# A change to a kernel

A Trainium2 kernel in Tile. Each change is traced through the code before it is run; then its result is given, and at the end why.

## The inputs

From the reference program:

~~~python
D_MODEL = 2048
BATCH = 1
SEQ = 256
DEPTH = 2
HEAD_DIM = 128
BR_WIDTH = 1024
N_BRANCH = 3
ROPE_THETA = 500000.0
ROPE_DIM = HEAD_DIM // 4
Q_BLOCK = 128
EPS = 1e-6
NEG_INF = -1e30
FORCE_SCORE = 1e6
DIFF_HEADS = BR_WIDTH // (2 * HEAD_DIM)
DIFF_NORM_EPS = 1e-5
NSA_HEADS = BR_WIDTH // HEAD_DIM
NSA_GROUPS = 2
NSA_REP = NSA_HEADS // NSA_GROUPS
CMP_LEN = 32
CMP_STRIDE = 16
SLC_LEN = 64
SLC_TOPK = 16
WINDOW = 512
SLC_Q_CHUNK = 64
SB_HEADS = BR_WIDTH // HEAD_DIM
NSA_KV = NSA_GROUPS * HEAD_DIM
IN_SPLITS = (
    2 * DIFF_HEADS * HEAD_DIM, 2 * DIFF_HEADS * HEAD_DIM, BR_WIDTH, BR_WIDTH,
    BR_WIDTH, NSA_KV, NSA_KV, NSA_KV, NSA_KV, NSA_KV, NSA_KV, 3 * NSA_HEADS, BR_WIDTH,
    BR_WIDTH, BR_WIDTH, BR_WIDTH, BR_WIDTH,
    N_BRANCH * D_MODEL,
)
N_IN = sum(IN_SPLITS)
kernel_name = "hybrid_diff_nsa_stickbreak_block"
_drawn_inputs = setup_inputs
def setup_inputs(seed: int = 0) -> dict:
    key = jax.random.key(seed)
    ks = jax.random.split(key, 20)
    f32 = jnp.float32
    def nrm(k, shape, s):
        return jax.random.normal(k, shape, f32) * s
    D = D_MODEL
    return {
        "x": nrm(ks[0], (BATCH, SEQ, D), 1.0),
        "c": nrm(ks[1], (BATCH, D), 1.0),
        "norm_pre_g": 1.0 + nrm(ks[2], (DEPTH, D), 0.05),
        "norm_post_g": 1.0 + nrm(ks[3], (DEPTH, D), 0.05),
        "w_ada": nrm(ks[4], (DEPTH, D, 3 * D), 0.5 * D ** -0.5),
        "b_ada": nrm(ks[5], (DEPTH, 3 * D), 0.01),
        "w_in": nrm(ks[6], (DEPTH, D, N_IN), D ** -0.5),
        "lambda_q1": nrm(ks[7], (DEPTH, HEAD_DIM), 0.1),
        "lambda_k1": nrm(ks[8], (DEPTH, HEAD_DIM), 0.1),
        "lambda_q2": nrm(ks[9], (DEPTH, HEAD_DIM), 0.1),
        "lambda_k2": nrm(ks[10], (DEPTH, HEAD_DIM), 0.1),
        "diff_norm_g": 1.0 + nrm(ks[11], (DEPTH, 2 * HEAD_DIM), 0.05),
        "cmp_pe_k": nrm(ks[12], (DEPTH, CMP_LEN, HEAD_DIM), 0.02),
        "cmp_w1_k": nrm(ks[13], (DEPTH, CMP_LEN * HEAD_DIM, HEAD_DIM), (CMP_LEN * HEAD_DIM) ** -0.5),
        "cmp_w2_k": nrm(ks[14], (DEPTH, HEAD_DIM, HEAD_DIM), HEAD_DIM ** -0.5),
        "cmp_pe_v": nrm(ks[15], (DEPTH, CMP_LEN, HEAD_DIM), 0.02),
        "cmp_w1_v": nrm(ks[16], (DEPTH, CMP_LEN * HEAD_DIM, HEAD_DIM), (CMP_LEN * HEAD_DIM) ** -0.5),
        "cmp_w2_v": nrm(ks[17], (DEPTH, HEAD_DIM, HEAD_DIM), HEAD_DIM ** -0.5),
        "w_branch": nrm(ks[18], (DEPTH, N_BRANCH, BR_WIDTH, D), BR_WIDTH ** -0.5),
        "w_out": nrm(ks[19], (DEPTH, D, D), D ** -0.5),
    }
def setup_inputs(seed=0):
    import zlib
    import numpy as np
    out = dict(_drawn_inputs(seed))
    spreads = {}
    factors = {'norm_post_g': 2.705,
     'b_ada': 3.169,
     'lambda_k1': 8.0,
     'lambda_q2': 3.947,
     'diff_norm_g': 3.988,
     'cmp_pe_k': 64.0,
     'cmp_pe_v': 32.617,
     'cmp_w1_k': 2.947,
     'cmp_w2_k': 2.901}
    for name, (base, spread) in spreads.items():
        noise = np.random.default_rng([zlib.crc32(name.encode()), seed]).standard_normal(out[name].shape)
        drawn = base * np.exp(spread * noise) if base else spread * noise
        out[name] = __import__('jax').numpy.asarray(drawn.astype(out[name].dtype))
    for name, factor in factors.items():
        out[name] = (out[name] * factor).astype(out[name].dtype)
    return out
~~~

## The kernel

This version passes the check below. Parts that the changes do not touch are left out, as marked.

~~~python
import math
from contextlib import ExitStack
import numpy as np
import concourse.bacc as bacc
import concourse.bass as bass
import concourse.tile as tile
from concourse import mybir
from concourse.masks import make_identity
F32 = mybir.dt.float32
F32R = mybir.dt.float32r
AF = mybir.ActivationFunctionType
OP = mybir.AluOpType
AX = mybir.AxisListType
P = 128
D = 2048
KD = D // P
S = 256
NT = S // P
DEPTH = 2
HD = 128
BW = 1024
KB = BW // P
# ... lines 23 to 30 left out
NW = 512
C_AQ, C_AK, C_AV, C_AZ = 0, 1024, 2048, 3072
C_NQ, C_NKV, C_NG, C_NZ = 4096, 5120, 6656, 6680
C_SQ, C_SK, C_SV, C_SZ = 7704, 8728, 9752, 10776
C_MG = 11800
# ... lines 36 to 66 left out
def body(ctx, tc, a, out):
# ... lines 68 to 70 left out
    wp = ep(tc.tile_pool(name="wp", bufs=1))
    big = ep(tc.tile_pool(name="big", bufs=1))
# ... lines 73 to 75 left out
    ps_mm = ep(tc.tile_pool(name="ps_mm", bufs=4, space=bass.MemoryType.PSUM))
    ps_at = ep(tc.tile_pool(name="ps_at", bufs=4, space=bass.MemoryType.PSUM))
    ep(tc.manual_schedule())
    def pbank():
        return ps_at.tile([P, NW], F32, tag="at", name="pbank")
    def mbank():
        return ps_mm.tile([P, NW], F32, tag="mm", name="mbank")
    def raw_tile():
        return wp.tile([P, 2 * NW], F32, tag="raw", name="raw", bufs=RAW_BUFS)
    def pj():
        return att.tile([P, NT, NW], F32, tag="pj", name="pj", bufs=5)
    def qk_tile():
        return att.tile([P, 4, S], F32, tag="qkT", name="qkT", bufs=3)
    def wk(n):
        return att.tile([P, NW], F32, tag="w", name="wk", bufs=WK_BUFS)[:, 0:n]
# ... lines 91 to 94 left out
    xs = big.tile([P, NT, D], F32, tag="mg", name="xs", bufs=1)
# ... lines 96 to 131 left out
    def vectors(l):
        n0, n1 = 64, 96
        pb = pbank()
# ... lines 135 to 140 left out
        if l == 0:
# ... lines 142 to 144 left out
            nc.vector.tensor_scalar(cT, th, 0.5, None, op0=OP.mult)
    def madd(acc, w, k, first):
        if first:
            nc.vector.tensor_scalar(acc, w, cT[:, k:k + 1], None, op0=OP.mult)
        else:
            nc.vector.scalar_tensor_tensor(acc, w, cT[:, k:k + 1], acc, op0=OP.mult, op1=OP.add)
    def colsum(pb, i, accs):
        for n, acc in enumerate(accs):
            nc.tensor.matmul(pb[:, i:i + 1], acc, ones[:, 0:1], start=(n == 0), stop=(n == len(accs) - 1))
    def finish_cols(l, third, dst, src, k0, n):
        vc = vcol[l]
        o = (V_BS, V_BC)[third] + k0
        nc.vector.tensor_add(dst[:, k0:k0 + n], src, vc[:, o:o + n])
        if third == 1:
            nc.vector.tensor_mul(dst[:, k0:k0 + n], dst[:, k0:k0 + n], vc[:, V_PG + k0:V_PG + k0 + n])
    def mod_cols(l):
        return [sm.tile([P, KD], F32, tag=f"col{l}{i}", name="col", bufs=1) for i in range(2)]
    def rms_rstd(ss, n, width, eps):
        ms = sm.tile([P, 8], F32, tag="ms", name="ms")
        nc.vector.tensor_scalar(ms[:, 0:n], ss, 1.0 / width, eps, op0=OP.mult, op1=OP.add)
# ... lines 165 to 167 left out
    def split(src, n, eng=None):
        wh = wp.tile([P, 2, NW], F32R, tag="wh", name="wh", bufs=4)
        wl = wp.tile([P, 2, NW], F32R, tag="wl", name="wl", bufs=4)
        nc.scalar.copy(wh[:, :, 0:n], src)
        (eng or nc.vector).tensor_tensor(wl[:, :, 0:n], src, wh[:, :, 0:n].bitcast(F32), op=OP.subtract)
        return wh, wl
    def mm3(o, hi, lo, wh, wl, first, last):
        nc.tensor.matmul(o, hi, wh, start=first, stop=False)
        nc.tensor.matmul(o, hi, wl, start=False, stop=False)
        nc.tensor.matmul(o, lo, wh, start=False, stop=last)
    class Sched:
        def __init__(self):
            self.tick_n = 0
            self.urgent = []
            self.lane = []
            self.last = {}
            self.bg = []
            self.bg_rate = 0.0
            self.bg_acc = 0.0
            self.width = 3
            self.gap = 2
        def add(self, g):
            self.lane.append(g)
            return g
# ... lines 192 to 199 left out
        def tick(self):
            self.tick_n += 1
            if self.urgent:
                self.urgent.pop(0)()
# ... lines 204 to 210 left out
        def step_bg(self):
            try:
                next(self.bg[0])
            except StopIteration:
                self.bg.pop(0)
                if self.bg:
                    self.step_bg()
        def flush_urgent(self):
            while self.urgent:
                self.urgent.pop(0)()
        def finish(self, gs):
            while any(g in self.lane for g in gs):
                for g in self.lane[:self.width]:
                    self.tick_n += 1
                    self.step(g)
        def flush_bg(self):
            while self.bg:
# ... lines 228 to 238 stand in the diff
            if i < n:
                j, h = halves[i]
                r = raw_tile().rearrange("p (k n) -> p k n", k=2)
                nc.sync.dma_start(r[:, :, 0:j.w], j.w_rows[:, 2 * h:2 * h + 2, j.c0:j.c0 + j.w])
                raws[i] = r
        def cast(i):
            if i < n:
                j, h = halves[i]
                casts[i] = split(raws.pop(i)[:, :, 0:j.w], j.w)
                load(i + RAW_AHEAD)
        for i in range(RAW_AHEAD):
            load(i)
        cast(0)
        pre()
        for i in range(1, L_CAST):
            cast(i)
# ... lines 255 to 261 stand in the diff
            sc.tick()
            wh, wl = casts.pop(i)
            w = j.w
            for t in range(NT):
# ... lines 266 to 272 stand in the diff
        c0 = third * D + j * NW
        wv = a["w_ada"][l].rearrange("(k p) n -> p k n", p=P)
        nu = KD // 2
        acc = big.tile([P, NW], F32, tag="acc", name="acc", bufs=1)
        def load(u):
            w = raw_tile().rearrange("p (k n) -> p k n", k=2)
            nc.sync.dma_start(w, wv[:, 2 * u:2 * u + 2, c0:c0 + NW])
            return w
        nxt = load(0)
        yield
        for u in range(nu):
            w = nxt
            if u + 1 < nu:
                nxt = load(u + 1)
            for k in range(2):
                madd(acc, w[:, k], 2 * u + k, u == 0 and k == 0)
            yield
        done(acc)
        yield
    def bg_cols(l):
        cols = mod_cols(l)
        def done(acc, third, j):
            pb = pbank()
            for i in range(4):
                colsum(pb, i, [acc[:, i * P:(i + 1) * P]])
            finish_cols(l, third, cols[third], pb[:, 0:4], 4 * j, 4)
        for third in range(2):
# ... lines 300 to 308 stand in the diff
            pgb = wk(NW)
            nc.sync.dma_start(pgb, a["norm_post_g"][l:l + 1, sl].to_broadcast((P, NW)))
            pb = pbank()
            nc.tensor.matmul(pb, ones, acc, start=True, stop=True)
            nc.vector.tensor_add(gp[:, sl], pb, gb)
# ... lines 314 to 320 stand in the diff
        return rms_rstd(ss, 1, D, EPS)
    def norm_x(xs, t, ssx):
        H = D // 2
        for j in range(2):
            sq = raw_tile()
            nc.scalar.activation(sq, xs[:, t, j * H:(j + 1) * H], AF.Square, accum_out=ssx[:, 2 * t + j:2 * t + j + 1])
        rstd = x_rstd(ssx, t)
        for j in range(2):
            nc.vector.tensor_scalar(xs[:, t, j * H:(j + 1) * H], xs[:, t, j * H:(j + 1) * H], rstd[:, 0:1], None,
                                    op0=OP.mult)
    def h_chunks(xn, k2, hh, hl, shift, scale):
        pb = pbank()
        for j in range(2):
            for t in range(NT):
                nc.tensor.transpose(pb[:, (2 * j + t) * P:(2 * j + t + 1) * P],
                                    xn[:, t, (2 * k2 + j) * P:(2 * k2 + j + 1) * P], ident)
        hf = wk(NW)
        for j in range(2):
            k = 2 * k2 + j
            sl = slice(j * S, (j + 1) * S)
            if j == 0:
                nc.vector.tensor_scalar(hf[:, sl], pb[:, sl], scale[:, k:k + 1], shift[:, k:k + 1],
                                        op0=OP.mult, op1=OP.add)
            else:
                nc.scalar.activation(hf[:, sl], pb[:, sl], AF.Identity, scale=scale[:, k:k + 1],
                                     bias=shift[:, k:k + 1])
        dh = hh[:, 2 * k2:2 * k2 + 2].rearrange("p k s -> p (k s)")
        dl = hl[:, 2 * k2:2 * k2 + 2].rearrange("p k s -> p (k s)")
        nc.scalar.copy(dh, hf)
        nc.vector.tensor_sub(dl, hf, dh.bitcast(F32))
    def evac(ps, dst, c0=0, w=NW):
        def f():
            for t in range(NT):
                nc.scalar.copy(dst[:, t, 0:w], ps[t][:, c0:c0 + w])
        return f
    def gate_evac(ps, dst, off, w, src_off=0):
        ths = []
        def f():
            for t in range(NT):
                th = wk(NW)
                nc.scalar.activation(th[:, 0:w], ps[t][:, src_off:src_off + w], AF.Tanh, scale=0.5)
                ths.append(th)
        def g():
            for t in range(NT):
                src = ps[t][:, src_off:src_off + w]
                nc.vector.scalar_tensor_tensor(dst[:, t, off:off + w], ths[t][:, 0:w], 1.0, src,
                                               op0=OP.add, op1=OP.mult)
        return [f, g]
    def rope(x, nh):
        for t in range(NT):
            v = x[:, t].rearrange("p (h d) -> p h d", d=HD)[:, 0:nh, 0:ROPE_DIM]
            sw = v.rearrange("p h (two f) -> p h two f", two=2)[:, :, ::-1, :]
            c = cosT[:, t].unsqueeze(1).to_broadcast((P, nh, ROPE_DIM))
            s = sinT[:, t].rearrange("p (two f) -> p two f", two=2).unsqueeze(1).to_broadcast((P, nh, 2, 16))
            tmp = sm.tile([P, 4, ROPE_DIM], F32, tag="ropet", name="ropet", bufs=2)
            nc.vector.tensor_mul(tmp[:, 0:nh].rearrange("p h (two f) -> p h two f", two=2), sw, s)
            nc.vector.tensor_mul(v, v, c)
            nc.vector.tensor_add(v, v, tmp[:, 0:nh])
    def post_T(x, nh, key, st):
        if nh:
            rope(x, nh)
            yield
        dst = st[key] = qk_tile()
        for t in range(NT):
            pb = pbank()
            for j in range(4):
                nc.tensor.transpose(pb[:, j * P:(j + 1) * P], x[:, t, j * P:(j + 1) * P], ident)
            nc.scalar.copy(dst[:, :, t * P:(t + 1) * P], pb.rearrange("p (j q) -> p j q", j=4))
            if t == NT - 1:
                st["ok"].add(key)
            yield
# ... lines 392 to 394 left out
    def y_tiles():
        yh = big.tile([P, 4, S], F32R, tag="yh", name="yh", bufs=2)
        yl = big.tile([P, 4, S], F32R, tag="yl", name="yl", bufs=2)
        return yh, yl
    def y_split(dh, dl, src):
        nc.scalar.mul(dh, src, 0.5)
        nc.vector.scalar_tensor_tensor(dl, src, 0.5, dh.bitcast(F32), op0=OP.mult, op1=OP.subtract)
# ... lines 402 to 419 left out
        for c, (lo, hi) in enumerate(((0, 128), (128, 256), (256, 512), (512, 768))):
# ... lines 421 to 424 left out
        pb = pbank()
# ... lines 426 to 430 left out
    def diff_head(hh, st, hf, zg, neglam, yt):
# ... lines 432 to 478 left out
        pb = pbank()
# ... lines 480 to 485 left out
    def stick_head(r, st, hf, yt):
        yield from need(st, f"cq{hf}", f"ck{hf}")
        qT, kT, v, zs = (st[f"c{n}{hf}"] for n in "qkvz")
        pb = pbank()
        nc.tensor.matmul(pb[:, 0:128], qT[:, r, 0:128], kT[:, r, 0:128], start=True, stop=True)
        nc.tensor.matmul(pb[:, 128:384], qT[:, r, 128:256], kT[:, r, 0:256], start=True, stop=True)
        sg = wk(384)
        nc.scalar.activation(sg, pb[:, 0:384], AF.Tanh, scale=0.5 * SCALE)
        yield
        nc.vector.scalar_tensor_tensor(sg, sg, 1.0, halfm, op0=OP.add, op1=OP.mult)
        un = wk(384)
        nc.vector.tensor_scalar(un, sg, -1.0, 1.0, op0=OP.mult, op1=OP.add)
        ib = wk(386)
        nc.gpsimd.memset(ib[:, 128:129], 1.0)
        nc.gpsimd.memset(ib[:, 385:386], 1.0)
        for (u0, w, i0) in ((0, 128, 0), (128, 256, 129)):
            u = un[:, u0:u0 + w][:, ::-1]
            on = ones[:, 0:1].to_broadcast((P, w))
            nc.vector.tensor_tensor_scan(ib[:, i0:i0 + w][:, ::-1], u, on, 1.0, op0=OP.mult, op1=OP.mult)
        for (u0, w, i0) in ((0, 128, 0), (128, 256, 129)):
            nc.vector.tensor_mul(sg[:, u0:u0 + w], sg[:, u0:u0 + w], ib[:, i0 + 1:i0 + w + 1])
        yield
        aT = transpose_to(sg, 3)
        yield
        po = pbank()
        vr = v[:, :, r * P:(r + 1) * P]
        nc.tensor.matmul(po[:, 0:128], aT[:, 0:128], vr[:, 0], start=True, stop=True)
        nc.tensor.matmul(po[:, 128:256], aT[:, 128:256], vr[:, 0], start=True, stop=False)
        nc.tensor.matmul(po[:, 128:256], aT[:, 256:384], vr[:, 1], start=False, stop=True)
        y = wk(256)
        nc.vector.tensor_mul(y.rearrange("p (t d) -> p t d", t=2), po[:, 0:256].rearrange("p (t d) -> p t d", t=2),
                             zs[:, :, r * P:(r + 1) * P])
        yield
        pb = pbank()
        for t in range(NT):
            nc.tensor.transpose(pb[:, t * P:(t + 1) * P], y[:, t * P:(t + 1) * P], ident)
        y_split(yt[0][:, r], yt[1][:, r], pb[:, 0:S])
    def compress(l, srcT, pe0, w1, w2, out):
        w2t = att.tile([P, P], F32, tag="w2t", name="w2t", bufs=2)
        nc.sync.dma_start(w2t, a[w2][l])
        wv = a[w1][l].rearrange("(c p) n -> p c n", p=P)
# ... lines 527 to 567 left out
    def nsa_post_kv(kv, st, b):
        rope(kv, 2)
        yield
        if b == 0:
            st["kwsT"] = qk_tile().rearrange("p (g b) s -> p g b s", g=2)
        kwsT = st["kwsT"]
        for t in range(NT):
            pb = pbank()
            for g in range(2):
                nc.tensor.transpose(pb[:, g * P:(g + 1) * P], kv[:, t, g * P:(g + 1) * P], ident)
            nc.scalar.copy(kwsT[:, :, b, t * P:(t + 1) * P],
                           pb[:, 0:2 * P].rearrange("p (g q) -> p g q", g=2))
        st["ok"].add(f"kw{b}")
        yield
    def nsa_cmp(g, st, po):
# ... lines 583 to 611 left out
        nc.vector.tensor_tensor(ecf, ecf, mx.unsqueeze(2).to_broadcast((P, 8, N_CMP)), op=OP.subtract)
# ... lines 613 to 616 left out
        nc.vector.tensor_reduce(sums, ecf, axis=AX.X, op=OP.add)
# ... lines 618 to 622 left out
        nc.vector.tensor_tensor(ecf, ecf, rc.unsqueeze(2).to_broadcast((P, 8, N_CMP)), op=OP.mult)
        for t in range(NT):
            nc.vector.tensor_mul(pc_pad[:, t, :, 0:N_CMP], ec[:, t],
                                 c01[:, t, 0:N_CMP].unsqueeze(1).to_broadcast((P, 4, N_CMP)))
# ... lines 627 to 629 left out
        for t in range(NT):
            po.append(pbank())
# ... lines 632 to 634 left out
    def nsa_head(g, r, st, po):
# ... lines 636 to 651 left out
        for c, (lo, hi) in enumerate([(0, 128), (128, 256), (256, 512), (512, 768)]):
            nc.vector.tensor_scalar(e[:, lo:hi], e[:, lo:hi], gr[:, c:c + 1], None, op0=OP.mult)
# ... lines 654 to 659 left out
        rs = slice(r * P, (r + 1) * P)
# ... lines 661 to 668 left out
    def nsa_out(po, st, g, yt, heads):
        while any(h in sc.lane for h in heads) or f"bzr{g}" not in st:
# ... lines 671 to 673 left out
        for t in range(NT):
            y = wk(NW)
            nc.vector.tensor_mul(y, po[t], zs[:, t])
            ys.append(y)
        yield
        for t in range(NT):
            pb = pbank()
            for j in range(4):
                nc.tensor.transpose(pb[:, j * P:(j + 1) * P], ys[t][:, j * P:(j + 1) * P], ident)
            tsl = slice(t * P, (t + 1) * P)
            y_split(yt[0][:, :, tsl], yt[1][:, :, tsl], pb.rearrange("p (j q) -> p j q", j=4))
            yield
    def lam_scalar(l):
        lt = vcol[l][:, V_LQ:V_LQ + 4]
        lp = sm.tile([P, 2], F32, tag="lp", name="lp", bufs=2)
        nc.vector.tensor_mul(lp, lt[:, 0:2], lt[:, 2:4])
        pb = pbank()
        nc.tensor.matmul(pb[:, 0:2], ones, lp, start=True, stop=True)
        le = sm.tile([P, 2], F32, tag="le", name="le", bufs=2)
        nc.scalar.activation(le, pb[:, 0:2], AF.Exp)
        li = 0.8 - 0.6 * math.exp(-0.3 * l)
        nl = sm.tile([P, 1], F32, tag="neglam", name="neglam", bufs=2)
        nc.vector.tensor_sub(nl, le[:, 1:2], le[:, 0:1])
        nc.vector.tensor_scalar(nl, nl, -li, None, op0=OP.add)
        dg = sm.tile([P, 2 * HD], F32, tag="dg", name="dg", bufs=DEPTH)
# ... lines 699 to 767 stand in the diff
        started = {}
        def begin():
            st["hh"] = big.tile([P, KD, S], F32R, tag="hh", name="hh", bufs=1)
            st["hl"] = big.tile([P, KD, S], F32R, tag="hl", name="hl", bufs=1)
            if l > 0:
                for k2 in range(KD // 2):
# ... lines 774 to 780 stand in the diff
        def h_act(k, t):
            tsl = slice(t * P, (t + 1) * P)
# ... lines 783 to 789 stand in the diff
                before = begin
            jobs.append(Job(w_in, c0, KD, w, h_act, before, done))
        jobs_begun = []
# ... lines 793 to 817 stand in the diff
        def merged_T(j):
            if j == 0:
                st["mh"] = big.tile([P, KD, S], F32R, tag="hh", name="mh", bufs=1)
                st["ml"] = big.tile([P, KD, S], F32R, tag="hl", name="ml", bufs=1)
            for k2 in (2 * j, 2 * j + 1):
                yield
                pb = pbank()
                for i in range(2):
                    for t in range(NT):
                        nc.tensor.transpose(pb[:, (2 * i + t) * P:(2 * i + t + 1) * P],
                                            st["merged"][:, t, (2 * k2 + i) * P:(2 * k2 + i + 1) * P], ident)
                dh = st["mh"][:, 2 * k2:2 * k2 + 2].rearrange("p k s -> p (k s)")
                dl = st["ml"][:, 2 * k2:2 * k2 + 2].rearrange("p k s -> p (k s)")
                y_split(dh, dl, pb)
        def branch_merge(br, yts, tasks):
# ... lines 833 to 839 stand in the diff
                        nc.scalar.activation(sg[:, t], ps[t], AF.Tanh, scale=0.5)
                sc.urgent.append(f)
            def y_done(ps, j):
                def f():
# ... lines 844 to 853 stand in the diff
                sc.urgent.append(f)
# ... lines 855 to 904 stand in the diff
            def chain():
                yield from need(st, "kcT")
                dst = st["kcT"]
                yield from compress(l, dst[:, 0:2], V_LQ + 32, "cmp_w1_k", "cmp_w2_k", st["bk"])
                yield from nsa_kcmp(st["bk"], kcmpT)
# ... lines 910 to 916 stand in the diff
            x = pj()
            v = att.tile([P, NT, 2 * P], F32, tag="vkv", name="vkv", bufs=2)
            st["vsw"].append(v)
            ek, ev = evac(ps, x, 0, 2 * P), evac(ps, v, 2 * P, 2 * P)
# ... lines 921 to 928 stand in the diff
        def launch_b(g):
            yt = y_tiles()
            st[f"yb{g}"] = yt
            po = []
            cm = sc.add(nsa_cmp(g, st, po))
            heads = [sc.add(nsa_head(g, r, st, po)) for r in range(4)]
            fin = sc.add(nsa_out(po, st, g, yt, [cm] + heads))
            st[f"tb{g}"] = [cm] + heads + [fin]
        w1 = (NGATE + NW) // 2
        def gz1(ps):
            gs = sm.tile([P, NT, NGATE], F32, tag="gs", name="gs", bufs=1)
            st["gs"] = gs
            st["bz0"] = pj()
            def f():
                for t in range(NT):
                    nc.scalar.activation(gs[:, t], ps[t][:, 0:NGATE], AF.Tanh, scale=0.5)
                nc.vector.tensor_scalar(gs, gs, 0.5, 0.5, op0=OP.mult, op1=OP.add)
            sc.urgent.append(f)
            sc.urgent.extend(gate_evac(ps, st["bz0"], 0, w1 - NGATE, NGATE))
        def gz2(ps):
            sc.urgent.extend(gate_evac(ps, st["bz0"], w1 - NGATE, w1))
            sc.urgent.append(lambda: (st.update(bzr0=1), launch_b(0)))
        proj_T(C_NQ, "bq0", 4)
        hjob(C_NG, gz1, w1)
# ... lines 953 to 959 stand in the diff
                    sc.flush_urgent()
                sc.finish([st["tm"][k // 4]])
            tsl = slice(t * P, (t + 1) * P)
            return st["mh"][:, k, tsl], st["ml"][:, k, tsl]
        def wout_before():
            sc.flush_bg()
            st["ssq"] = sm.tile([P, NT, D // NW], F32, tag="ssq", name="ssq", bufs=1)
            st["xo"] = []
            for t in range(NT):
                for j in range(2):
                    x = pj().rearrange("p t n -> p (t n)")
                    nc.sync.dma_start(x, x_dram[l][t][:, j * 1024:(j + 1) * 1024])
                    st["xo"].append(x)
        def o_done(ps, j):
            def f():
                if j == 0:
                    st["oo"] = big.tile([P, NT, D], F32, tag="mg", name="oo", bufs=1)
                sl = slice(j * NW, (j + 1) * NW)
                for t in range(NT):
                    nc.scalar.activation(st["oo"][:, t, sl], ps[t], AF.Square, accum_out=st["ssq"][:, t, j:j + 1])
                    nc.vector.tensor_mul(st["oo"][:, t, sl], ps[t], st["gp"][:, sl])
            sc.urgent.append(f)
        wo = a["w_out"][l].rearrange("(k p) n -> p k n", p=P)
        for j in range(D // NW):
            jobs.append(Job(wo, j * NW, KD, NW, m_act, wout_before if j == 0 else None,
                            lambda ps, j=j: o_done(ps, j)))
        def end():
            sc.flush_urgent()
            oo = st["oo"]
            rs = []
            for t in range(NT):
                ss = sm.tile([P, 1], F32, tag="sso", name="sso")
                nc.vector.tensor_reduce(ss, st["ssq"][:, t], axis=AX.X, op=OP.add)
                rstd = rms_rstd(ss, 1, D, EPS)
                rs.append(rstd)
            H = D // 2
            ssx = sm.tile([P, 2 * NT], F32, tag="ssx", name="ssx", bufs=1)
            for t in range(NT):
                for j in range(2):
                    sl = slice(j * H, (j + 1) * H)
                    nc.vector.scalar_tensor_tensor(oo[:, t, sl], oo[:, t, sl], rs[t][:, 0:1], st["xo"][2 * t + j],
                                                   op0=OP.mult, op1=OP.add)
                    nc.sync.dma_start(x_dram[l + 1][t][:, sl], oo[:, t, sl])
                    if l + 1 < DEPTH:
                        sq = raw_tile()
                        nc.scalar.activation(sq, oo[:, t, sl], AF.Square, accum_out=ssx[:, 2 * t + j:2 * t + j + 1])
            if l + 1 < DEPTH:
                for t in range(NT):
                    rstd = x_rstd(ssx, t)
                    for j in range(2):
                        v = oo[:, t, j * H:(j + 1) * H]
                        if t == 0:
                            nc.vector.tensor_scalar(v, v, rstd[:, 0:1], None, op0=OP.mult)
                        else:
                            nc.scalar.mul(v, v, rstd[:, 0:1])
            S_["xs"] = oo
            if l + 1 < DEPTH:
                S_["mcols"] = S_["ncols"]
        return pre, begin_rest, end
    S_ = {"mcols": mod_cols(0)}
    jobs = []
    pre0, rest0, end0 = layer(0, S_, jobs)
    ends = [end0]
    for l in range(1, DEPTH):
        n0 = len(jobs)
        _, _, e = layer(l, S_, jobs)
        b, prev_end = jobs[n0].before, ends[-1]
        jobs[n0].before = lambda b=b, prev_end=prev_end: (prev_end(), b())
        ends.append(e)
    def pre():
        pre0()
        nc.sync.dma_start(con, a["consts"])
        S_["lam"] = {}
        sc.lane.insert(0, misc())
# ... lines 1034 to 1057 left out
~~~

## The check

Each version is built for the chip and then run in the instruction-level simulator with its race detector on. The run must end, and the outputs must be finite and agree with the reference within bounds. A version can fail by a data race, a semaphore race, a deadlock, NaN or inf, wrong values, a read of memory that it has not written, or a refusal by the build. The simulator fills memory that was never written with NaN and refuses most reads of bytes that still belong to an earlier tile. Tile gives a tile its slot at its first write; tiles of one tag take their slots in the order in which the code first writes them, while other ready work may be reordered; a deadlock over slots is found when the kernel is built.

## Change 1, to the kernel above

~~~diff
--- before.py
+++ after.py
@@ -228,11 +228,11 @@
                 self.step_bg()
     sc = Sched()
     class Job:
-        def __init__(self, w_rows, c0, nk, w, act, before=None, done=None):
+        def __init__(self, w_rows, c0, nk, w, act, before=None, done=None, k0=0):
             self.w_rows, self.c0, self.nk, self.w, self.act = w_rows, c0, nk, w, act
-            self.before, self.done = before, done
+            self.before, self.done, self.k0 = before, done, k0
     def run_jobs(jobs, pre):
-        halves = [(j, h) for j in jobs for h in range(j.nk // 2)]
+        halves = [(j, h) for j in jobs for h in range(j.k0 // 2, j.nk // 2)]
         n = len(halves)
         raws, casts = {}, {}
         def load(i):
@@ -255,7 +255,7 @@
         for i in range(n):
             j, h = halves[i]
             cast(i + L_CAST)
-            if h == 0:
+            if 2 * h == j.k0:
                 if j.before is not None:
                     j.before()
                 j.ps = [mbank() for _ in range(NT)]
@@ -266,7 +266,7 @@
                 for kk in range(2):
                     k = 2 * h + kk
                     hi, lo = j.act(k, t)
-                    mm3(j.ps[t][:, 0:w], hi, lo, wh[:, kk, 0:w], wl[:, kk, 0:w], k == 0, k == j.nk - 1)
+                    mm3(j.ps[t][:, 0:w], hi, lo, wh[:, kk, 0:w], wl[:, kk, 0:w], k == j.k0, k == j.nk - 1)
             if h == j.nk // 2 - 1:
                 j.done(j.ps)
     def ada_steps(l, third, j, done):
@@ -300,9 +300,11 @@
             for j in range(D // NW):
                 sc.bg.append(ada_steps(l, third, j, lambda acc, third=third, j=j: done(acc, third, j)))
         return cols
-    def bg_gate(l):
-        gp = big.tile([P, D], F32, tag="gp", name="gp", bufs=1)
+    def bg_gate(l, st):
         def done(acc, j):
+            if j == 0:
+                st["gp"] = big.tile([P, D], F32, tag="gp", name="gp", bufs=1)
+            gp = st["gp"]
             sl = slice(j * NW, (j + 1) * NW)
             gb = wk(NW)
             nc.sync.dma_start(gb, a["b_ada"][l:l + 1, 2 * D + j * NW:2 * D + (j + 1) * NW].to_broadcast((P, NW)))
@@ -314,7 +316,6 @@
             nc.vector.tensor_mul(gp[:, sl], gp[:, sl], pgb)
         for j in range(D // NW):
             sc.bg.append(ada_steps(l, 2, j, lambda acc, j=j: done(acc, j)))
-        return gp
     def x_rstd(ssx, t):
         ss = sm.tile([P, 1], F32, tag="ssn", name="ssn")
         nc.vector.tensor_add(ss, ssx[:, 2 * t:2 * t + 1], ssx[:, 2 * t + 1:2 * t + 2])
@@ -699,69 +700,95 @@
         nc.sync.dma_start(dg, a["diff_norm_g"][l:l + 1, :].to_broadcast((P, 2 * HD)))
         nc.vector.tensor_scalar(dg, dg, 1.0 - li, None, op0=OP.mult)
         return nl, dg
-    def start_layer0(hh, hl, w_in, cols, mcols):
-        ps = [[mbank() for _ in range(NT)] for _ in range(2)]
-        ps.append([pbank() for _ in range(NT)])
+    def start_layer0(hh, hl, w_in, cols, parts, plan, mcols):
         wv = a["w_ada"][0].rearrange("(k p) n -> p k n", p=P)
         CW = 2 * P
         NP = KD // 2
-        seq = [(k2, u) for k2 in range(NP) for u in range(NP + len(cols))]
-        raws = {}
+        seq = []
+        done_k = [0] * len(cols)
+        for p in range(NP):
+            ws = [(i, k) for i, ks in plan[p] for k in ks]
+            assert all(k < p for _, k in ws)
+            for u in range(NP):
+                seq.append(("a", p, u))
+                lo, hi = u * len(ws) // NP, (u + 1) * len(ws) // NP
+                seq.extend(("w",) + x for x in ws[lo:hi])
+        ends = {(i, ks[-1]) for pl in plan for i, ks in pl}
+        begins = {(i, ks[0]) for pl in plan for i, ks in pl}
+        raws, banks, accs = {}, {}, {}
+        events = {}
         state = [0]
-        def ada_load(dst, k2, u):
-            v = dst.rearrange("p (k h n) -> p k h n", k=2, h=2)
-            for h in range(2):
-                c0 = h * D + k2 * CW
-                nc.sync.dma_start(v[:, :, h], wv[:, 2 * u:2 * u + 2, c0:c0 + CW])
-            return dst.rearrange("p (k n) -> p k n", k=2)
         def load_next():
-            if state[0] < len(seq):
-                k2, u = seq[state[0]]
-                if u < NP:
-                    raws[k2, u] = ada_load(raw_tile(), k2, u)
+            n = state[0]
+            if n < len(seq):
+                kind, x, y = seq[n]
+                r = raw_tile()
+                if kind == "a":
+                    v = r.rearrange("p (k h n) -> p k h n", k=2, h=2)
+                    for h in range(2):
+                        c0 = h * D + x * CW
+                        nc.sync.dma_start(v[:, :, h], wv[:, 2 * y:2 * y + 2, c0:c0 + CW])
                 else:
-                    r = raw_tile().rearrange("p (k n) -> p k n", k=2)
-                    c0 = cols[u - NP]
-                    nc.sync.dma_start(r, w_in[:, 2 * k2:2 * k2 + 2, c0:c0 + NW])
-                    raws[k2, u] = r
+                    c0 = cols[x]
+                    nc.sync.dma_start(r.rearrange("p (k n) -> p k n", k=2),
+                                      w_in[:, 2 * y:2 * y + 2, c0:c0 + NW])
+                raws[n] = r.rearrange("p (k n) -> p k n", k=2)
                 state[0] += 1
-        def take(k2, u):
-            return raws.pop((k2, u))
-        def matmuls(k2, wts):
-            for i, (wh, wl) in enumerate(wts):
+        def at(s, f):
+            events.setdefault(s, []).append(f)
+        def colsums(p):
+            pb = pbank()
+            for i in range(4):
+                colsum(pb, i, [acc[:, i * P:(i + 1) * P] for acc in accs[p]])
+            for third in range(2):
+                finish_cols(0, third, mcols[third], pb[:, 2 * third:2 * third + 2], 2 * p, 2)
+            h_chunks(xs, p, hh, hl, mcols[0], mcols[1])
+        def matmuls(i, k2, wh, wl):
+            if (i, k2) in begins:
+                banks[i] = [mbank() for _ in range(NT)]
+            for t in range(NT):
+                tsl = slice(t * P, (t + 1) * P)
                 for kk in range(2):
                     k = 2 * k2 + kk
-                    for t in range(NT):
-                        tsl = slice(t * P, (t + 1) * P)
-                        mm3(ps[i][t], hh[:, k, tsl], hl[:, k, tsl], wh[:, kk], wl[:, kk], k == 0, k == KD - 1)
+                    mm3(banks[i][t], hh[:, k, tsl], hl[:, k, tsl], wh[:, kk], wl[:, kk],
+                        (i, k2) in begins and kk == 0, (i, k2) in ends and kk == 1)
+        def spill(i):
+            first = done_k[i] == 0
+            done_k[i] = 1
+            for t in range(NT):
+                if first:
+                    nc.scalar.copy(parts[i][:, t], banks[i][t])
+                else:
+                    nc.vector.tensor_add(parts[i][:, t], parts[i][:, t], banks[i][t])
         for _ in range(RAW_BUFS - 1):
             load_next()
         vectors(0)
         ssx = sm.tile([P, 2 * NT], F32, tag="ssx", name="ssx", bufs=1)
         for t in range(NT):
             norm_x(xs, t, ssx)
-        prev = None
-        for k2 in range(NP):
-            accs = [wk(NW), wk(NW)]
-            for u in range(NP):
-                w = take(k2, u)
+        def run_events(n):
+            for f in events.pop(n, ()):
+                f()
+        for n, (kind, x, y) in enumerate(seq):
+            w = raws.pop(n)
+            if kind == "a":
+                if y == 0:
+                    accs[x] = [wk(NW), wk(NW)]
                 for k in range(2):
-                    madd(accs[k], w[:, k], 2 * u + k, u == 0)
-                load_next()
-            if prev is not None:
-                matmuls(*prev)
-            wts = []
-            for i in range(len(cols)):
-                wts.append(split(take(k2, NP + i), NW, nc.gpsimd))
-                load_next()
-            pb = pbank()
-            for i in range(4):
-                colsum(pb, i, [acc[:, i * P:(i + 1) * P] for acc in accs])
-            for third in range(2):
-                finish_cols(0, third, mcols[third], pb[:, 2 * third:2 * third + 2], 2 * k2, 2)
-            h_chunks(xs, k2, hh, hl, mcols[0], mcols[1])
-            prev = (k2, wts)
-        return ps, lambda: matmuls(*prev)
+                    madd(accs[x][k], w[:, k], 2 * y + k, y == 0)
+                if y == NP - 1:
+                    at(n + 1, lambda p=x: colsums(p))
+            else:
+                wh, wl = split(w, NW, nc.gpsimd)
+                at(n + 3, lambda i=x, k=y, wh=wh, wl=wl: matmuls(i, k, wh, wl))
+                if (x, y) in ends:
+                    at(n + 4, lambda i=x: spill(i))
+            load_next()
+            run_events(n)
+        def rest():
+            for n in sorted(events):
+                run_events(n)
+        return rest
     def layer(l, S_, jobs):
         w_in = a["w_in"][l].rearrange("(k p) n -> p k n", p=P)
         st = {"tm": [], "ok": set()}
@@ -774,7 +801,7 @@
                     h_chunks(S_["xs"], k2, st["hh"], st["hl"], *S_["mcols"])
                 begin_rest()
         def begin_rest():
-            st["gp"] = bg_gate(l)
+            bg_gate(l, st)
             if l + 1 < DEPTH:
                 S_["ncols"] = bg_cols(l + 1)
             sc.bg_rate = 0.42 if l + 1 < DEPTH else 0.16
@@ -783,7 +810,14 @@
             return st["hh"][:, k, tsl], st["hl"][:, k, tsl]
         def hjob(c0, done, w=NW, before=None):
             if c0 in started:
-                done(started[c0])
+                pt, k0 = started[c0]
+                def tail(ps):
+                    def f():
+                        for t in range(NT):
+                            nc.vector.tensor_add(pt[:, t], pt[:, t], ps[t])
+                    sc.urgent.insert(0, f)
+                    done([pt[:, t] for t in range(NT)], pt)
+                jobs.append(Job(w_in, c0, KD, w, h_act, before, tail, k0))
                 return
             if l > 0 and not jobs_begun:
                 jobs_begun.append(1)
@@ -793,25 +827,40 @@
         pre = None
         if l == 0:
             begin()
-            first = (C_AQ, C_AK, C_AV)
-            banks, pre = start_layer0(st["hh"], st["hl"], w_in, first, S_["mcols"])
-            started.update(zip(first, banks))
+            first = [C_MG + j * NW for j in range(4)] + [C_AQ, C_AK, C_AV, C_AZ]
+            gpv = big.tile([P, D], F32, tag="gp", name="gpv", bufs=1).rearrange("p (j t n) -> p j t n", j=2, t=NT)
+            qv = qk_tile().rearrange("p j s -> p (j s)").rearrange("p (t n) -> p t n", t=NT)
+            parts = [gpv[:, 0], gpv[:, 1], qv] + [pj() for _ in range(5)]
+            lo, hi = range(4), range(4, 8)
+            plan = [[]] + [[(i, ks) for i in ts] for ts, ks in (
+                (lo, [0]), (hi, [0, 1]), (lo, [1, 2]), (hi, [2, 3]), (lo, [3, 4]), (hi, [4, 5]), (lo, [5, 6]))]
+            pre = start_layer0(st["hh"], st["hl"], w_in, first, parts, plan, S_["mcols"])
+            for i, c0 in enumerate(first):
+                started[c0] = parts[i], (14 if i < 4 else 12)
         def proj_T(c0, key, nh, post=None):
-            def done(ps):
-                x = pj()
-                sc.urgent.append(evac(ps, x))
-                sc.add(post_T(x, nh, key, st))
-                if post is not None:
-                    post()
+            def done(ps, x=None):
+                e = None
+                if x is None:
+                    x = pj()
+                    e = evac(ps, x)
+                def f():
+                    if e is not None:
+                        e()
+                    sc.add(post_T(x, nh, key, st))
+                    if post is not None:
+                        post()
+                sc.urgent.append(f)
             hjob(c0, done)
         def proj_v(c0, key):
-            def done(ps):
-                st[key] = pj()
-                sc.urgent.append(evac(ps, st[key]))
+            def done(ps, x=None):
+                if x is None:
+                    x = pj()
+                    sc.urgent.append(evac(ps, x))
+                st[key] = x
             hjob(c0, done)
         def proj_z(c0, key, post):
-            def done(ps):
-                st[key] = pj()
+            def done(ps, x=None):
+                st[key] = pj() if x is None else x
                 sc.urgent.extend(gate_evac(ps, st[key], 0, NW))
                 sc.urgent.append(post)
             hjob(c0, done)
@@ -833,7 +882,12 @@
             wb = a["w_branch"][l, br].rearrange("(k p) n -> p k n", p=P)
             sigs = {}
             def m_done(ps, j):
-                sg = pj()
+                if br == 0:
+                    if "merged" not in st:
+                        st["merged"] = big.tile([P, NT, D], F32, tag="mg", name="merged", bufs=1)
+                    sg = st["merged"][:, :, j * NW:(j + 1) * NW]
+                else:
+                    sg = pj()
                 sigs[j] = sg
                 def f():
                     for t in range(NT):
@@ -844,10 +898,8 @@
                     sg = sigs[j]
                     for t in range(NT):
                         dst = st["merged"][:, t, j * NW:(j + 1) * NW]
-                        if br == 0:
-                            nc.vector.scalar_tensor_tensor(dst, sg[:, t], 1.0, ps[t], op0=OP.add, op1=OP.mult)
-                        else:
-                            nc.vector.scalar_tensor_tensor(sg[:, t], sg[:, t], 1.0, ps[t], op0=OP.add, op1=OP.mult)
+                        nc.vector.scalar_tensor_tensor(sg[:, t], sg[:, t], 1.0, ps[t], op0=OP.add, op1=OP.mult)
+                        if br != 0:
                             nc.gpsimd.tensor_tensor(dst, dst, sg[:, t], op=OP.add)
                     if br == 1:
                         st["tm"].append(sc.add(merged_T(j)))
@@ -855,50 +907,57 @@
             def y_before():
                 sc.flush_urgent()
                 sc.finish([g for key in tasks for g in st[key]])
-                if "merged" not in st:
-                    st["merged"] = big.tile([P, NT, D], F32, tag="mg", name="merged", bufs=1)
             def y_act(k, t):
                 yh, yl = st[yts[k // 4]]
                 tsl = slice(t * P, (t + 1) * P)
                 return yh[:, k % 4, tsl], yl[:, k % 4, tsl]
-            for j in range(D // NW):
-                hjob(C_MG + br * D + j * NW, lambda ps, j=j: m_done(ps, j))
-            for j in range(D // NW):
-                jobs.append(Job(wb, j * NW, KB, NW, y_act, y_before if j == 0 else None,
-                                lambda ps, j=j: y_done(ps, j)))
-        for hf in range(2):
+            def m_jobs():
+                for j in range(D // NW):
+                    hjob(C_MG + br * D + j * NW, lambda ps, x=None, j=j: m_done(ps, j))
+            def y_jobs():
+                for j in range(D // NW):
+                    jobs.append(Job(wb, j * NW, KB, NW, y_act, y_before if j == 0 else None,
+                                    lambda ps, j=j: y_done(ps, j)))
+            return m_jobs, y_jobs
+        def launch_a(hf):
+            z = st[f"az{hf}"]
+            for t in range(NT):
+                zv = z[:, t].rearrange("p (h d) -> p h d", h=2)
+                nc.gpsimd.tensor_tensor(zv, zv, S_["lam"][l][1].unsqueeze(1).to_broadcast((P, 2, 2 * HD)),
+                                        op=OP.mult)
+            yt = y_tiles()
+            st[f"ya{hf}"] = yt
+            st[f"ta{hf}"] = [sc.add(diff_head(i, st, hf, z, S_["lam"][l][0], yt)) for i in range(2)]
+        def launch_c(hf):
+            yt = y_tiles()
+            st[f"yc{hf}"] = yt
+            st[f"tc{hf}"] = [sc.add(stick_head(i, st, hf, yt)) for i in range(4)]
+        def proj_a(hf):
             o = hf * NW
-            def launch_a(hf=hf):
-                z = st[f"az{hf}"]
-                for t in range(NT):
-                    zv = z[:, t].rearrange("p (h d) -> p h d", h=2)
-                    nc.gpsimd.tensor_tensor(zv, zv, S_["lam"][l][1].unsqueeze(1).to_broadcast((P, 2, 2 * HD)),
-                                            op=OP.mult)
-                yt = y_tiles()
-                st[f"ya{hf}"] = yt
-                st[f"ta{hf}"] = [sc.add(diff_head(i, st, hf, z, S_["lam"][l][0], yt))
-                                 for i in range(2)]
             proj_T(C_AQ + o, f"aq{hf}", 4)
             proj_T(C_AK + o, f"ak{hf}", 4)
             proj_v(C_AV + o, f"av{hf}")
-            proj_z(C_AZ + o, f"az{hf}", launch_a)
-        branch_merge(0, ["ya0", "ya1"], ["ta0", "ta1"])
-        for hf in range(2):
-            o = hf * NW
-            def launch_c(hf=hf):
-                yt = y_tiles()
-                st[f"yc{hf}"] = yt
-                st[f"tc{hf}"] = [sc.add(stick_head(i, st, hf, yt))
-                                 for i in range(4)]
-            proj_T(C_SQ + o, f"cq{hf}", 0)
-            proj_T(C_SK + o, f"ck{hf}", 0)
-            proj_v(C_SV + o, f"cv{hf}")
-            proj_z(C_SZ + o, f"cz{hf}", launch_c)
-        branch_merge(2, ["yc0", "yc1"], ["tc0", "tc1"])
+            proj_z(C_AZ + o, f"az{hf}", lambda: launch_a(hf))
+        mA, yA = branch_merge(0, ["ya0", "ya1"], ["ta0", "ta1"])
+        mC, yC = branch_merge(2, ["yc0", "yc1"], ["tc0", "tc1"])
+        mB, yB = branch_merge(1, ["yb0", "yb1"], ["tb0", "tb1"])
+        proj_a(0)
+        mA()
+        proj_a(1)
+        proj_v(C_SV, "cv0")
+        proj_z(C_SZ, "cz0", lambda: None)
+        yA()
+        proj_T(C_SQ, "cq0", 0)
+        proj_T(C_SK, "ck0", 0, lambda: launch_c(0))
+        proj_T(C_SQ + NW, "cq1", 0)
+        proj_T(C_SK + NW, "ck1", 0)
+        proj_v(C_SV + NW, "cv1")
+        proj_z(C_SZ + NW, "cz1", lambda: launch_c(1))
+        mC()
+        yC()
         def kc_done(ps):
             x = pj()
-            sc.urgent.append(evac(ps, x))
-            sc.add(post_T(x, 2, "kcT", st))
+            e = evac(ps, x)
             st["bk"], st["bv"] = [], []
             kcmpT = att.tile([P, 2 * N_CMP], F32, tag="kcmpT", name="kcmpT", bufs=1)
             st["kcmpT"] = kcmpT
@@ -910,7 +969,11 @@
                 st["ok"].add("kcmp")
                 yield from compress(l, dst[:, 2:4], V_LQ + 64, "cmp_w1_v", "cmp_w2_v", st["bv"])
                 st["ok"].add("vcmp")
-            sc.add(chain())
+            def f():
+                e()
+                sc.add(post_T(x, 2, "kcT", st))
+                sc.add(chain())
+            sc.urgent.append(f)
         def kv_done(ps, b):
             if b == 0:
                 st["vsw"] = []
@@ -921,8 +984,8 @@
             def f():
                 ek()
                 ev()
+                sc.add(nsa_post_kv(x, st, b))
             sc.urgent.append(f)
-            sc.add(nsa_post_kv(x, st, b))
         hjob(C_NKV, kc_done)
         for b in range(2):
             hjob(C_NKV + (b + 1) * NW, lambda ps, b=b: kv_done(ps, b))
@@ -953,7 +1016,8 @@
         hjob(C_NG + w1, gz2, w1)
         proj_T(C_NQ + NW, "bq1", 4, lambda: launch_b(1))
         proj_z(C_NZ + NW, "bz1", lambda: st.update(bzr1=1))
-        branch_merge(1, ["yb0", "yb1"], ["tb0", "tb1"])
+        mB()
+        yB()
         def m_act(k, t):
             if t == 0 and k % 4 == 0:
                 if len(st["tm"]) <= k // 4:
~~~

### Trace

1. Hunks in order.
- `Job`/`run_jobs`: new `k0`; halves, `before`, `mbank` allocation and `start` begin at `k0`.
- `bg_gate`: tag `gp` (bufs 1) is allocated in `done` at j == 0.
- `start_layer0`: interleaved ada and weight stream; PSUM `mm` pairs per plan step; spills into SBUF `parts`; event table.
- `begin_rest`: passes `st`.
- `hjob`: started columns become tail jobs adding `ps` into `pt`.
- Layer 0: `parts` = two halves of `gpv` (tag `gp`), `qv` (tag `qkT`, bufs 3), five `pj` (bufs 5).
- `proj_T/v/z`: reuse of `x`; `post_T` is added inside the urgent closure.
- `m_done`/`y_done`: branch 0 sigmoid lives in `merged` (tag `mg`, bufs 1).
- Job order rearranged; `kc_done` and `kv_done` defer `sc.add`.

2. Is contraction coverage complete? For i < 4 the plan gives k2 = 0; 1,2; 3,4; 5,6, so k 0..13, and the tail has k0 = 14. For i ≥ 4 it gives 0,1; 2,3; 4,5, so k 0..11, with k0 = 12. `begins` for lo is {0,1,3,5} and `ends` {0,2,4,6}; (i,0) is both. For hi, begins {0,2,4} and ends {1,3,5}. The assert holds: p=1 k 0, p=2 k ≤ 1, p=7 k ≤ 6. Tails run `k == j.k0` as start and `k == 15` as stop. Every k is covered once.

3. Event timing. p=0 has 8 "a" entries, n=0..7, and `colsums(0)` fires at n=8. For p=1, ws has 4 items; u=0 gives lo=0, hi=0, u=1 gives hi=1. So a(1,0)=8, a(1,1)=9, w=10, and matmuls at 13, after `h_chunks(0)`. For p=2, one w follows each a, in order (4,0),(4,1),(5,0). p=1 ends with a(1,7) at 18, w at 19, and `colsums(1)` at 19. w(4,1) at 23 multiplies at 26. In general `colsums(p)` fires on the entry after a(p,7), and chunk p is first needed three or more entries into p+1. `hh` is written before it is read. Leftover events run sorted in `rest`, with matmuls at n+3 before the spill at n+4.

4. `mm` slots (4). Each column holds 2 banks from begin to spill. p=1: matmuls(0) at 13, spill at 14; next w at 13, matmuls at 16. p=2: (4,0) matmuls at 24, (4,1) at 26, spill at 27; (5,0) at n=25, matmuls at 28. At most two pairs overlap, and each spill is coded before the third pair. Each bank holds one accumulation group with `start` on its first matmul, which the Trainium skill, "PSUM — Partial Sum Buffer", requires. In `run_jobs`, job j+1's first `sc.tick()` pops tail `f`, inserted at position 0, so banks free before job j+2. The ring suffices.

5. `wh`/`wl` (bufs 4): a split at n is read at n+3. With alternation at most 2 or 3 are live. At the end, `cast(0)` precedes `pre()`: seq ends a(7,7), w(3,6); w(3,5) two entries earlier has matmuls at N, w(3,6) at N+2. Live tiles are w(3,5), w(3,6) and cast(0), three of four. Later casts follow `rest`.

6. `wk` accumulators: accs[p] live until the entry after a(p,7). Only for p=0 is that a(1,0), where two pairs are live: four tiles. `WK_BUFS` is left out; the attention stages hold `sg`, `un`, `ib` per head, at width 3.

7. Tag `pj` (5 slots). Parts 3..7 take all five. Job order: AQ, AK, AV, AZ tails, then MG0..3 tails, then aq1. AQ and AK are released by `post_T`. Part 3 is released by `m_done` j=3. av0 and az0 are held until `diff_head` 0 ends. aq1 and ak1 are transient; av1 and az1 take two. Then cv0 and cz0 follow: six claims if av0 and az0 persist. The cv0 evac is coded about 4 long jobs (32 ticks) plus tails after `launch_a(0)`. Five live (av0, az0, av1, az1, cv0) fit; cz0 comes one further job later, 40 ticks on. Lane stepping is left out; heads have few yields, so ta0 is coded well before. In layer 1 `xo` tiles are released in `prev_end`.

8. Tag `qkT` (3 slots). `qv` is part 2, released when MG2's tail add and Tanh have read it. aq0 and ak0 take the other two. aq1's `post_T` comes after `mA`. ak1 needs a slot from aq0 or ak0: the same demand as before, with more ticks in between. cq0 follows `yA`, whose `y_before` finishes ta0 and ta1.

9. Tag `gp` (1 slot): can `bg_gate` block the vector queue before `gpv` is released? `done(acc,0)` writes `gp` after about 10 background steps; at rate 0.42 that is about tick 24. `gpv` is last read by MG1's Tanh. Ticks: four hi tails of 2 halves each give 8, MG0 is tick 9, MG1 tick 10. Urgent pops one per tick: AQ [add, f], AK [add, f], AV [add], AZ [add, f, g, post]; MG tails put their add at the front and Tanh at the back. From tick 9 the queue gains AZ's 4, then 2 per tick through tick 13: 12 items, popped by about tick 20. MG1's Tanh is about ninth, near tick 17, before 24. The margin rests on the unseen tick body. The PSUM banks are freed by the front-inserted adds, so no `mm` cycle forms; AZ's `gate_evac` reads `pt`, not PSUM.

10. Tag `mg` (1 slot). `merged` is first written by Tanh after `xs` was last read in `colsums(7)`, run in `rest`. In layer 1, `begin` consumes `oo` through `h_chunks` in job 0's `before`, ahead of `mA`. For br 0, `sg` aliases `dst`, so the in-place multiply yields (tanh+1)·ps. `yA`, `yC`, `yB` keep the write-then-add order.

11. In-place `gate_evac` with `x`: `th` is taken from `pt` first, then `dst = (th+1)*src` elementwise on one view; the inputs are full-partition SBUF. The add precedes it through `insert(0)`. Can a reader of `av0` precede its add? AV's add pops at tick 7, `launch_a` after tick 9.

12. `launch_c(0)` now hangs on ck0. `cv0` and `cz0` were evacuated by the end of `yA`'s flush, and `need` guards cq and ck. `yh`/`yl` (bufs 2): ya0 and ya1 are released by `yA`'s matmuls, coded earlier. `pj` during C: cv0, cz0, cv1, cz1, then `mC` wants four `sg` tiles held until `yC`. That needs three of the four released, as in the earlier order, and tc0 now starts sooner. `launch_b(1)` inside `f` follows the `post_T` add; `tb1` exists by `y_before`'s flush.

13. Operands: `tensor_add(parts, parts, banks)` has one PSUM input, which is legal on VectorE. GpSimd `split` touches SBUF only. `qv` is 4·256 = 2·512 floats, `gpv` is 2·2·512; both match their tags, so there is no space growth. `st["gp"]` is set before `o_done` by `flush_bg`.

14. No certain fault was found. The possible ones are slot cycles at build, on `gp` (step 9) or `pj` (step 7), both depending on unseen tick lines. The riskiest new access is `gpv` sharing tag `gp`, closed by `if j == 0: st["gp"] = big.tile(...)` coming after MG1's Tanh in code order. The forecast is a pass.

Verdict before the run: it passes the check (chance of passing: 66 in 100).

### Result

The version passed the check.

## Why change 1 passed

A near version deadlocked:

~~~text
DeadlockException: Deadlock detected!
Tile mbank_2031 (needed by I-2043, InstMatmult from kernel.py::175) is waiting for a slot of tag 'mm' of pool 'ps_mm' (bufs=4); all of that tag's slots are held by mbank_1980, mbank_1981, mbank_2003, mbank_2004.
Tile wh_2055 (needed by I-2057, InstTensorCopy from kernel.py::171) is waiting for a slot of tag 'wh' (without tag= or offset=, a tile's tag is its name) of pool 'wp' (bufs=4); all of that tag's slots are held by wh_1946, wh_1974, wh_1997, wh_2025.
[cut]
~~~

From that version to this one:

~~~diff
--- before.py
+++ after.py
@@ -816,5 +816,5 @@
                         for t in range(NT):
                             nc.vector.tensor_add(pt[:, t], pt[:, t], ps[t])
-                    sc.urgent.append(f)
+                    sc.urgent.insert(0, f)
                     done([pt[:, t] for t in range(NT)], pt)
                 jobs.append(Job(w_in, c0, KD, w, h_act, before, tail, k0))
~~~

The version holds because the tail jobs give their PSUM banks back in time. A tail has two halves (k0 = 12) or one (k0 = 14), so one or two `sc.tick()` calls, and each tick pops one urgent item. Each tail takes two of the four `mm` slots, and `f` in `tail` is their only reader; `done` is handed SBUF views of `pt`. A safe rule, from the code and the message: code that add before the job two later writes a new `mbank`. `sc.urgent.insert(0, f)` makes the next job's first tick emit it.

The near version has `sc.urgent.append(f)`. AZ queues four items, and the MG0 and MG1 ticks (9 and 10) pop two of them. MG0's add then stands behind AZ's `g` and `post`. Tick 11 pops `g`, and MG2's matmuls ask for slots while MG0 and MG1 hold all four. This count assumes the left-out lines of `tick` pop nothing more. The message fits: a matmul waits for an `mm` slot with four `mbank` tiles holding them, likely those pairs, and a later write waits for `wh`, whose four tiles likely await the stalled matmuls. The adds likely sit behind the `split` work tied to that slot. Tile found the cycle while building, so no program resulted.

On a chip. No chip run of this version is shown, and a pass in the simulator leaves that open.

The trace in hindsight. Step 4 decided it: `f`, "inserted at position 0", frees the banks before job j+2. Step 14 named `gp` as riskiest; the near run points to `mm`.

Step 9 is false in "MG1's Tanh is about ninth, near tick 17": from tick 9 the pops are four adds and MG3's, AZ's three, MG0's Tanh, then MG1's Tanh, tenth, tick 18. Its "about 10 background steps" stands: one yield and eight loop steps put `done` at the tenth `next`, and 10 / 0.42 gives tick 24 if the background steps start at tick 1.

Step 10 is false in "run in `rest`": `colsums(7)` is set for the entry after a(7,7), which is w(3,6), the last entry of the loop, so it runs inside the loop; `xs` is still read before `merged` is written. Step 7 is false in "plus tails": `launch_a(0)` pops at tick 16, after the MG tails, the cv0 evac pops at tick 53, 37 ticks on, and cz0 is written in the flush after tick 60, 44 ticks on. Step 8's "more ticks in between" does not hold when counted from `launch_a(0)`: ak1's `post_T` is added 13 ticks later in both versions.

Steps 6, 7 and 9 rested on left-out lines (`WK_BUFS`, the tick body). The pass settles the `gp`, `pj` and `qkT` slot doubts for this build.

To carry over. When a change shortens jobs to one or two ticks while the PSUM-freeing read waits in a queue popped once per tick, count pops against pushes and check that each bank's last read is coded before the ring of slots wraps.
